# A change to a kernel

A Trainium2 kernel in raw Bass. Each change is traced through the code before it is run; then its result is given, and at the end why.

## The inputs

From the reference program:

~~~python
D_MODEL = 2048
BATCH = 1
SEQ = 512
DEPTH = 1
DN_H = 8
DN_DK = 128
DN_DV = 128
DN_CHUNK = 64
CONV_K = 5
SWA_HQ = 8
SWA_HKV = 2
SWA_HD = 128
WINDOW = 128
BLOCK = 128
ROPE_DIM = SWA_HD // 4
ROPE_THETA = 500000.0
D_FF = 4 * D_MODEL
EPS = 1e-6
DN_QK = DN_H * DN_DK
DN_V = DN_H * DN_DV
DN_CONV_CH = 2 * DN_QK + DN_V
IN_SIZES = (DN_CONV_CH, DN_V, 2 * DN_H, 2 * DN_H, SWA_HQ * SWA_HD, 2 * SWA_HKV * SWA_HD, 2 * D_MODEL)
IN_WIDTH = DN_CONV_CH + DN_V + 4 * DN_H + SWA_HQ * SWA_HD + 2 * SWA_HKV * SWA_HD + 2 * D_MODEL
kernel_name = "hybrid_deltanet_swa_adaln_block"
_drawn_inputs = setup_inputs
def setup_inputs(seed: int = 0) -> dict:
    key = jax.random.key(seed)
    ks = jax.random.split(key, 20)
    f32 = jnp.float32
    def dense(k, shape, fan_in):
        return jax.random.normal(k, shape, f32) * (fan_in ** -0.5)
    def gain(k, n):
        return 1.0 + 0.02 * jax.random.normal(k, (DEPTH, n), f32)
    x = jax.random.normal(ks[0], (BATCH, SEQ, D_MODEL), f32)
    c = jax.random.normal(ks[1], (BATCH, D_MODEL), f32)
    w_ada = dense(ks[2], (DEPTH, D_MODEL, 6 * D_MODEL), D_MODEL)
    b_ada = 0.02 * jax.random.normal(ks[3], (DEPTH, 6 * D_MODEL), f32)
    norm1_w = gain(ks[4], D_MODEL)
    w_in = dense(ks[5], (DEPTH, D_MODEL, IN_WIDTH), D_MODEL)
    conv_w = dense(ks[6], (DEPTH, CONV_K, DN_CONV_CH), CONV_K)
    dn_a_log = jnp.log(jax.random.uniform(ks[7], (DEPTH, 2, DN_H), f32, minval=1.0, maxval=16.0))
    dt = jnp.exp(jax.random.uniform(ks[8], (DEPTH, 2, DN_H), f32,
                                    minval=math.log(1e-3), maxval=math.log(1e-1)))
    dn_dt_bias = dt + jnp.log(-jnp.expm1(-dt))
    dn_out_norm_w = gain(ks[9], DN_DV)
    w_dn_proj = dense(ks[10], (DEPTH, DN_V, D_MODEL), DN_V)
    q_norm_w = gain(ks[11], SWA_HD)
    k_norm_w = gain(ks[12], SWA_HD)
    sink = jax.random.normal(ks[13], (DEPTH, SWA_HQ), f32)
    w_swa_proj = dense(ks[14], (DEPTH, SWA_HQ * SWA_HD, D_MODEL), SWA_HQ * SWA_HD)
    w_out = dense(ks[15], (DEPTH, D_MODEL, D_MODEL), D_MODEL)
    norm2_w = gain(ks[16], D_MODEL)
    w_mlp_in = dense(ks[17], (DEPTH, D_MODEL, D_FF), D_MODEL)
    w_mlp_out = dense(ks[18], (DEPTH, D_FF, D_MODEL), D_FF)
    return {"x": x, "c": c, "w_ada": w_ada, "b_ada": b_ada, "norm1_w": norm1_w, "w_in": w_in,
            "conv_w": conv_w, "dn_a_log": dn_a_log, "dn_dt_bias": dn_dt_bias,
            "dn_out_norm_w": dn_out_norm_w, "w_dn_proj": w_dn_proj, "q_norm_w": q_norm_w,
            "k_norm_w": k_norm_w, "sink": sink, "w_swa_proj": w_swa_proj, "w_out": w_out,
            "norm2_w": norm2_w, "w_mlp_in": w_mlp_in, "w_mlp_out": w_mlp_out}
def setup_inputs(seed=0):
    import zlib
    import numpy as np
    out = dict(_drawn_inputs(seed))
    spreads = {}
    factors = {'norm1_w': 7.587,
     'dn_out_norm_w': 8.0,
     'q_norm_w': 8.0,
     'k_norm_w': 8.0,
     'sink': 8.0,
     'norm2_w': 15.571}
    for name, (base, spread) in spreads.items():
        noise = np.random.default_rng([zlib.crc32(name.encode()), seed]).standard_normal(out[name].shape)
        drawn = base * np.exp(spread * noise) if base else spread * noise
        out[name] = __import__('jax').numpy.asarray(drawn.astype(out[name].dtype))
    for name, factor in factors.items():
        out[name] = (out[name] * factor).astype(out[name].dtype)
    return out
~~~

## The kernel

This version passes the check below. Parts that the changes do not touch are left out, as marked.

~~~python
import math
from contextlib import ExitStack
import concourse.bass as bass
from concourse import mybir
import numpy as np
FP32 = mybir.dt.float32
FP32R = mybir.dt.float32r
ACT = mybir.ActivationFunctionType
ALU = mybir.AluOpType
AX = mybir.AxisListType
P = 128
SEQ, D, DFF = 512, 2048, 8192
KT = D // P
HEADS, KV_HEADS = 8, 2
NCH = SEQ // P
CONV_K = 5
EPS = 1e-6
SCALE = float(P) ** -0.5
QKV_T, Z_T = 24, 8
LEVELS = 7
SBUF_END = 229344
EXP_AND_LN = 6
ROWS, COLS = 8, 256
SLOT = ROWS * COLS
SW_BODIES, DN_BODIES, Z_BODIES, OUT_BODIES = 3, 6, 2, 4
BLOCKS = D // COLS
CHUNKS = DFF // (ROWS * P)
S_ATT = 4 * (SW_BODIES + DN_BODIES + Z_BODIES)
S_DELTA = S_ATT + 2 * HEADS
S_MERGE = S_DELTA + 2 * HEADS
S_OUT = S_MERGE + 2 * BLOCKS
S_MLP = S_OUT + 4 * OUT_BODIES
N_SLOTS = S_MLP + 16 * CHUNKS
ADA_G = 6 * D // 512
ADA_A = 8
ADA_DN = ADA_A + 2 * SW_BODIES
ADA_Z = ADA_DN + DN_BODIES
C_COL, BADA, N1W, N2W, CONVW = 0, 16, 112, 128, 144
ONW, QNW, KNW, DTB, ALOG, SINK, EPSC, LNS, ONEC = 264, 265, 266, 267, 283, 299, 307, 308, 309
N_PAR = 310
SH1, SC1, GA1, SH2, SC2, GA2 = (KT * n for n in range(6))
M_IDENT, M_LE, M_GE = 0, 1, 2
M_KEEP_T, M_KEEP = 3, 5
M_LVL = 7
M_BAND, M_ROT, M_COS, M_SIN = 21, 24, 25, 29
N_MASK = 33
# ... lines 47 to 71 left out
SC_G, SC_GC, SC_BETA, SC_NBE, SC_KD, SC_EGL = range(6)
SP_G, SP_LEFT, SP_DVE_ALL, SP_ACT_ALL = 6, 7, 20, 12
def hybrid_block_kernel(nc, wstream, adastream, wsmall, xT, params, maskc, outT):
    ctx = ExitStack()
    cursor = [16512]
    def size_of(shape):
        return (4 * int(np.prod(shape[1:])) + 31) // 32 * 32
    def lasting(name, shape, dt=FP32):
        t = nc.alloc_sbuf_tensor_at(name, shape, dt, offset=cursor[0])
        cursor[0] += size_of(shape)
        return t
# ... lines 83 to 99 left out
    def phase(start=0):
        where = [phase_base + start]
        def take(name, shape, dt=FP32):
            t = nc.alloc_sbuf_tensor_at(name, shape, dt, offset=where[0])
            where[0] += size_of(shape)
            assert where[0] <= SBUF_END
            phase_end[0] = where[0]
            return t
        return take
# ... lines 109 to 130 left out
    q_raw = [r(f"q_raw{b}", [P, SEQ]) for b in range(2)]
# ... lines 132 to 144 left out
    dm = r("dm", [P, M_BAND, P])
    qkv = r("qkv", [P, 3, SEQ])
    z_s = r("z_s", [P, SEQ])
    hs = r("hs", [P, 2, 6, NCH])
# ... lines 149 to 152 left out
    bv, aT, amat, qd, Tm, Xm, Ym = ([r(f"{n}{d}", [P, NCH, P]) for d in range(2)] for n in ("bv", "aT", "amat", "qd", "Tm", "Xm", "Ym"))
# ... lines 154 to 164 left out
    bank = [ctx.enter_context(nc.psum_tensor(f"bank{n}", [P, 512], FP32)) for n in range(8)]
    def chunked(ap, n=NCH):
        return ap.rearrange("p (c n) -> p c n", c=n)
    def scratch(name, n):
        return nc.dram_tensor(name, [n, P, SEQ], FP32)
    sw_d, dn_d, z_d = scratch("sw_d", 12), scratch("dn_d", QKV_T), scratch("z_d", Z_T)
    y_d, gate_d = scratch("y_d", KT), scratch("gate_d", 2 * KT)
    def tiles_of(t, first, n=1):
        return t[bass.ds(first, n)].rearrange("a p n -> p a n")
    def sem(name):
        return ctx.enter_context(nc.semaphore(name))
    def sems(name, n=2):
        return [sem(f"{name}{b}") for b in range(n)]
    raw_full = sems("raw_full", 4)
    par_in, x_in, x_back, mask_in, sp_in, kv_in = (sem(n) for n in ("par_in", "x_in", "x_back", "mask_in", "sp_in", "kv_in"))
    stg_stored, q_in, a_stored, gst_stored = sems("stg_stored"), sems("q_in"), sems("a_stored"), sems("gst_stored")
# ... lines 181 to 191 left out
    aq_sq, aq_summed, aq_ln, aq_rinv, aq_normed, aq_turned, aq_roped, aq_step = (
        sem(n) for n in ("aq_sq", "aq_summed", "aq_ln", "aq_rinv", "aq_normed", "aq_turned", "aq_roped", "aq_step"))
# ... lines 194 to 199 left out
    exponents, decays, a_made, t_first, t_made, x_turned, x_copied = (
        sem(n) for n in ("exponents", "decays", "a_made", "t_first", "t_made", "x_turned", "x_copied"))
# ... lines 202 to 210 left out
    Y_ORDER = [*range(HEADS, KT), *range(HEADS)]
    GATE_HEADS = BLOCKS
# ... lines 213 to 216 left out
        def load(stream, s, b):
            sp.dma_start(raw[b][:, :], stream[bass.ds(s, 1)].rearrange("a p n -> (a p) n")).then_inc(raw_full[b], 16)
# ... lines 219 to 227 left out
        def load_w(s, b):
            sp.wait_ge(lo_done, s - 1)
            load(wstream, s, b)
        def load_ada(g, j):
            sp.wait_ge(ada_step, g * 16 + 4 * j - 4)
            load(adastream, g * 4 + j, 2 + j % 2)
        def load_body(i, first, g, groups):
            for j in range(4):
                load_w(i * 4 + (4 * first + 2 + j), j % 2)
                for q in range(groups * j, groups * (j + 1)):
                    load_ada(g + q // 4, q % 4)
# ... lines 239 to 249 left out
    def _(pool):
# ... lines 251 to 255 left out
        for b in range(2):
            pool.memset(xpad[b][:, :, :], 0.0).then_inc(pad_set, 1)
        pool.dma_start(sp_raw[:, :], wsmall).then_inc(sp_in, 16)
        pool.dma_start(tri[:, :, :], chunked(maskc[:, P * M_LE:P * (M_GE + 1)], 2)).then_inc(sp_in, 16)
        def store_block(dst, i, n, b):
            pool.dma_start(tiles_of(dst, i * 4 + 2 * b, 2), stg[b][:, :, :]).then_inc(stg_stored[b], 16)
            pool.wait_ge(stg_stored[b], (i + n + 1) * 16)
            pool.sem_inc(stg_free, 1)
        with pool.Fori(0, SW_BODIES) as i:
            for b in range(2):
                pool.wait_ge(evac[b], i + 2)
                store_block(sw_d, i, 0, b)
        pool.dma_start(am[:, :, :], chunked(maskc[:, P * M_BAND:], 12)).then_inc(mask_in, 16)
        pool.dma_start(a_id[:, :], maskc[:, 0:P]).then_inc(mask_in, 16)
        for n in range(KV_HEADS):
            pool.dma_start(q_raw[n][:, :], sw_d[HEADS + n]).then_inc(kv_in, 16)
            pool.dma_start(v_raw[n][:, :], sw_d[HEADS + KV_HEADS + n]).then_inc(kv_in, 16)
        with pool.Fori(0, DN_BODIES) as i:
            for b in range(2):
                pool.wait_ge(silu_done, i * 2 + b + 1)
                store_block(dn_d, i, SW_BODIES, b)
        with pool.Fori(0, Z_BODIES) as i:
            for b in range(2):
                pool.wait_ge(evac[b], i + (SW_BODIES + DN_BODIES + 2))
                store_block(z_d, i, SW_BODIES + DN_BODIES, b)
        for b in range(2):
            pool.wait_ge(aq_normed, b + 1)
            pool.dma_start(q_raw[b][:, :], sw_d[b]).then_inc(q_in[b], 16)
        pool.wait_ge(sp_dve, SP_DVE_ALL)
        pool.wait_ge(sp_act, SP_ACT_ALL)
        pool.dma_start(dm[:, :, :], chunked(maskc[:, 0:P * M_BAND], M_BAND)).then_inc(mask_in, 16)
        def load_head(h):
            for n in range(3):
                pool.dma_start(qkv[:, n:n + 1, :], tiles_of(dn_d, h + HEADS * n)).then_inc(head_in, 16)
        load_head(0)
        pool.dma_start(z_s[:, :], z_d[0]).then_inc(z_in, 16)
        def store_gates(n, b, before):
            pool.wait_ge(gate_out, n + 2)
            pool.dma_start(tiles_of(gate_d, n * 2, 2), gst[b][:, :, :]).then_inc(gst_stored[b], 16)
            pool.wait_ge(gst_stored[b], (before + 1) * 16)
            pool.sem_inc(gst_free, 1)
        def store_head(i, b):
            store_gates(i * 2 + b, b, i)
            pool.wait_ge(ao_copied, i * 2 + (b + 2))
            pool.dma_start(tiles_of(y_d, i * 2 + (HEADS + b)), a_out[b][:, :].unsqueeze(1)).then_inc(a_stored[b], 16)
            pool.wait_ge(a_stored[b], (i + 1) * 16)
            pool.sem_inc(a_free, 1)
        with pool.Fori(0, HEADS // 2 - 1) as i:
            for b in range(2):
                pool.wait_ge(aq_normed, i * 2 + KV_HEADS + b + 1)
                pool.dma_start(q_raw[b][:, :].unsqueeze(1), tiles_of(sw_d, i * 2 + 2 + b)).then_inc(q_in[b], 16)
                store_head(i, b)
        for b in range(2):
# ... lines 309 to 322 left out
        def load_gates(n, b):
            for g in range(2):
                pool.dma_start(gates[b][:, 2 * g:2 * g + 2, :], tiles_of(gate_d, n * 2 + KT * g, 2)).then_inc(gates_in[b], 16)
# ... lines 326 to 344 left out
    SPLIT_FREE = 16 * (ADA_A + 1)
    PAIRS = KT // 2
    @block.scalar
    def _(act):
        eps = par[:, EPSC:EPSC + 1]
        def load_exp_and_ln():
            act.add_instruction(mybir.InstLoadActFuncSet(name=nc.get_next_instruction_name(), act_func_set_id=EXP_AND_LN, ins=[], outs=[]))
        def split_hi(s, b):
            act.wait_ge(raw_full[b], (s - b) * 8 + SPLIT_FREE)
            act.wait_ge(slot_used, s - 1)
            act.activation(w_hi[b][:, :], raw[b][:, :], ACT.Copy).then_inc(hi_done, 1)
        def squares(n, b, tiles):
            if not isinstance(n, int) or n >= 2:
                act.wait_ge(sq_used, n - 1)
            act.activation(sq[b][:, :, :], xs[:, tiles, :], ACT.Square).then_inc(sq_done, 1)
        def inverse_root(n):
            act.wait_ge(sq_used, PAIRS * (n + 1))
            act.activation(lnb[:, :], bank[4][:, :], ACT.Ln, bias=eps, scale=1.0 / D).then_inc(ln_done, 1)
            act.wait_ge(ln_done, n + 1)
            act.activation(rstd[:, :], lnb[:, :], ACT.Exp, scale=-0.5).then_inc(rstd_done, 1)
        def norm(n, weights=False):
            shift = (SH1, SH2)[n]
            for k in range(KT):
                if weights and k in (2, 8):
                    b = k // 8
                    act.wait_ge(raw_full[b], SPLIT_FREE)
                    act.activation(w_hi[b][:, :], raw[b][:, :], ACT.Copy).then_inc(hi_done, 1)
                act.wait_ge(scaled_done, KT * n + k + 1)
                act.activation(act_hi[:, k, :], scaled[k % 4][:, :], ACT.Identity, bias=mod[:, shift + k:shift + k + 1]).then_inc(h_hi, 1)
# ... lines 374 to 384 left out
        def block_out(i, first, b, dst, func=ACT.Copy):
            act.wait_ge(slot_used, i * 4 + (4 * first + 2 * b + 2))
            for t in range(2):
                last = act.activation(dst[:, t, :], bank[2 * b + t][:, :], func)
            last.then_inc(evac[b], 1)
# ... lines 390 to 405 left out
        def inverse_rms(n, at):
            act.wait_ge(aq_summed, n + 1)
            act.activation(q_ri[:, :], bank[at][:, :], ACT.Ln, bias=eps, scale=1.0 / P).then_inc(aq_ln, 1)
            act.wait_ge(aq_ln, n + 1)
            act.activation(q_ri[:, :], q_ri[:, :], ACT.Exp, scale=-0.5).then_inc(aq_rinv, 1)
        def key_squares(n):
            if n:
                act.wait_ge(aq_summed, n)
            act.activation(q_sq[:, :], q_raw[n][:, :], ACT.Square).then_inc(aq_sq, 1)
# ... lines 415 to 417 left out
        for n in range(KV_HEADS):
            act.wait_ge(av_turned, n + 1)
            act.activation(v_tok[n][:, :, :], chunked(bank[4 + n][:, :]), ACT.Copy).then_inc(av_copied, 1)
        act.activation(e_alog[:, :], par[:, ALOG:ALOG + 16], ACT.Exp).then_inc(sp_act, 1)
        act.wait_ge(sp_summed, 1)
        act.activation(q_nrm[0:32, :], bank[6][0:32, :], ACT.Copy).then_inc(sp_act, 1)
        act.wait_ge(sp_summed, 2)
        act.activation(logits[:, :, :], chunked(bank[6][:, 0:NCH * 32]), ACT.Copy).then_inc(sp_act, 1)
        act.wait_ge(sp_act, 3)
        act.activation(e_beta[:, :, :], logits[:, :, 0:16], ACT.Exp, scale=-1.0).then_inc(sp_act, 1)
        for t in range(4 * Z_BODIES):
            first = SW_BODIES + DN_BODIES
# ... lines 430 to 435 left out
            if t == 0:
                inverse_rms(0, 4)
                act.wait_ge(sp_dve, 2)
                act.activation(a_exp[:, :, :], a_abs[:, :, :], ACT.Exp, scale=-1.0).then_inc(sp_act, 1)
                act.wait_ge(sp_act, 5)
                act.activation(a_ln[:, :, :], a_exp[:, :, :], ACT.Ln, bias=par[:, ONEC:ONEC + 1]).then_inc(sp_act, 1)
            if t == 1:
                key_squares(1)
            if t == 2:
                act.wait_ge(aq_normed, 1)
                inverse_rms(1, 4)
                act.wait_ge(cums_done, 1)
                for d in range(2):
                    act.activation(g_cum[:, :, 8 * d:8 * d + 8], chunked(bank[6][:, 64 * d:64 * d + 64])[:, :, 8 * d:8 * d + 8], ACT.Copy).then_inc(sp_act, 1)
                act.activation(g_sum[:, :, :], chunked(bank[6][:, 128:192]), ACT.Copy).then_inc(sp_act, 1)
                act.wait_ge(sp_act, 9)
                act.activation(e_cum[:, :, :], g_cum[:, :, :], ACT.Exp).then_inc(sp_act, 1)
                act.activation(e_sum[:, :, :], g_sum[:, :, :], ACT.Exp).then_inc(sp_act, 1)
                act.wait_ge(sp_dve, SP_LEFT)
                act.activation(e_left[:, :, :], g_left[:, :, :], ACT.Exp).then_inc(sp_act, 1)
        def gates_to_stage(n, b, free, at):
            act.wait_ge(slot_used, n * 2 + (S_ATT + 2))
            act.wait_ge(gst_free, free)
            for t in range(2):
                last = act.activation(gst[b][:, t, :], bank[at + t][:, :], ACT.Copy)
            last.then_inc(gate_out, 1)
        for kv in range(KV_HEADS):
            with act.Fori(0, 2) as i:
                for b in range(2):
                    h = i * 2 + (4 * kv + b)
                    act.wait_ge(q_in[b], i * 16 + (32 * kv + 16))
                    act.activation(q_sq[:, :], q_raw[b][:, :], ACT.Square).then_inc(aq_sq, 1)
                    act.wait_ge(aq_normed, h + KV_HEADS)
                    inverse_rms(h + KV_HEADS, 2)
                    split_hi(h * 2 + (S_ATT + 1), 1)
                    act.wait_ge(negated, h + 1)
                    for c in range(NCH):
                        act.activation(prob[:, c, :], prob[:, c, :], ACT.Exp, bias=s_neg[:, c:c + 1], accum_out=s_sum[:, c:c + 1]).then_inc(p_exp, 1)
                    act.wait_ge(p_step, h * 3 + 1)
                    act.activation(e_sink[:, :], s_sink[:, :], ACT.Exp).then_inc(sink_exp, 1)
                    split_hi(h * 2 + (S_ATT + 2), 0)
                    gates_to_stage(h, b, h + 1, 0)
                    act.wait_ge(ao_mm, h + 1)
                    act.wait_ge(a_free, h + 1)
                    act.activation(a_out[b][:, :], bank[4][:, :], ACT.Copy).then_inc(ao_copied, 1)
        act.wait_ge(mask_in, 48)
        load_exp_and_ln()
        with act.Fori(0, HEADS) as h:
            act.wait_ge(head_in, h * 48 + 48)
            act.wait_ge(o_summed, h + 1)
            act.activation(nsq[0][:, :], qkv[:, 0, :], ACT.Square).then_inc(qk_sq, 1)
            act.wait_ge(o_normed, h + 1)
            act.activation(nsq[1][:, :], qkv[:, 1, :], ACT.Square).then_inc(qk_sq, 1)
            for k in range(2):
                act.wait_ge(qk_sum, h * 2 + k + 1)
                act.activation(nsq[k][:, :], bank[k][:, :], ACT.Ln, bias=eps).then_inc(qk_ln, 1)
                act.wait_ge(qk_ln, h * 2 + k + 1)
                if k == 0:
                    act.activation(nsq[k][:, :], nsq[k][:, :], ACT.Exp, scale=-0.5, bias=par[:, LNS:LNS + 1]).then_inc(qk_rinv, 1)
                else:
                    act.activation(nsq[k][:, :], nsq[k][:, :], ACT.Exp, scale=-0.5).then_inc(qk_rinv, 1)
            split_hi(h * 2 + (S_DELTA + 1), 1)
            act.wait_ge(v_turned, h + 1)
            act.wait_ge(hs_set, h + 1)
            for d in range(2):
                for c in range(NCH):
                    last = act.activation(bv[d][:, c, :], bank[3][:, c * P:(c + 1) * P], ACT.Copy, scale=hs[:, d, SC_BETA, c:c + 1])
            last.then_inc(bv_done, 1)
            act.wait_ge(k_turned, h + 1)
            act.activation(k_tok[:, :, :], chunked(bank[2][:, :]), ACT.Copy).then_inc(ktok_done, 1)
            for d in range(2):
                act.wait_ge(exponents, h * 2 + d + 1)
                act.activation(aT[d][:, :, :], aT[d][:, :, :], ACT.Exp)
                act.activation(amat[d][:, :, :], amat[d][:, :, :], ACT.Exp, scale=-1.0)
                act.activation(qd[d][:, :, :], chunked(bank[2 + d][:, :]), ACT.Exp).then_inc(decays, 1)
            for d in range(2):
                act.wait_ge(x_turned, h * 2 + d + 1)
                act.activation(Xm[d][:, :, :], chunked(bank[2 + d][:, :]), ACT.Copy).then_inc(x_copied, 1)
            split_hi(h * 2 + (S_DELTA + 2), 0)
            for s in range(NCH):
                for d in range(2):
                    c = s if d == 0 else NCH - 1 - s
                    act.wait_ge(vn_mm[d], h * NCH + s + 1)
                    act.activation(vnew[d][:, :], bank[d][:, P:2 * P], ACT.Copy)
                    act.activation(vdec[d][:, :], bank[d][:, P:2 * P], ACT.Copy, scale=hs[:, d, SC_KD, c:c + 1]).then_inc(v_copied[d], 1)
            act.wait_ge(o_mm, h + 1)
            act.wait_ge(y_free, h + 1)
            act.activation(o_t[:, :], bank[2][:, :], ACT.Copy).then_inc(of_copied, 1)
            act.wait_ge(o_sum, h + 1)
            act.activation(nsq[0][:, :], o_t[:, :], ACT.Square).then_inc(o_sq, 1)
            act.wait_ge(o_summed, h + 2)
            act.activation(nsq[1][:, :], bank[0][:, :], ACT.Ln, bias=eps, scale=1.0 / P).then_inc(o_ln, 1)
            act.wait_ge(o_ln, h + 1)
            act.activation(nsq[1][:, :], nsq[1][:, :], ACT.Exp, scale=-0.5).then_inc(o_rinv, 1)
            gates_to_stage(h + GATE_HEADS, 0, h + (GATE_HEADS + 2), 4)
        split_hi(S_MERGE + 1, 1)
        act.wait_ge(y_gated, HEADS)
        for n, tile in enumerate(Y_ORDER):
            act.wait_ge(restg_in[n % 4], 16 * (n // 4 + 1))
            act.activation(y_hi[:, tile, :], restg[n % 4][:, :], ACT.Copy).then_inc(re_hi, 1)
        with act.Fori(0, BLOCKS // 2) as i:
            for b in range(2):
# ... lines 538 to 541 left out
                act.wait_ge(m_full, i * 2 + (b + 1))
                act.activation(act_hi[:, bass.ds(i * 4 + 2 * b, 2), :], gates[b][:, 0:2, :], ACT.Copy).then_inc(m_hi, 1)
        def out_block(i, b):
            split_hi(i * 4 + (S_OUT + 2 + 2 * b), 0)
            act.wait_ge(x1_done, i * 2 + (b + 3))
            squares(i * 2 + (PAIRS + b), b, bass.ds(i * 4 + 2 * b, 2))
            split_hi(i * 4 + (S_OUT + 3 + 2 * b), 1)
# ... lines 549 to 553 left out
        def mlp_in(c):
            with act.Fori(0, 2) as i:
                for b in range(2):
                    split_hi(c * 16 + i * 4 + (S_MLP + 2 + 2 * b), 0)
                    act.wait_ge(slot_used, c * 16 + i * 4 + (S_MLP + 2 * b + 2))
                    act.wait_ge(u_ready[b], c * 2 + i + 1)
                    for t in range(2):
                        last = act.activation(urelu[b][:, t, :], bank[2 * b + t][:, :], ACT.Relu)
                    last.then_inc(u_relu[b], 1)
                    act.wait_ge(u_sq, c * 4 + i * 2 + (b + 1))
                    act.activation(u_hi[:, bass.ds(i * 4 + 2 * b, 2), :], urelu[b][:, :, :], ACT.Copy).then_inc(u_high, 1)
                    split_hi(c * 16 + i * 4 + (S_MLP + 3 + 2 * b), 1)
        with act.Fori(0, CHUNKS - 1) as c:
# ... lines 567 to 574 left out
    def _(dve):
        def split_lo(s, b):
            dve.wait_ge(hi_done, s + 1)
            dve.tensor_tensor(w_lo[b][:, :], raw[b][:, :], w_hi[b][:, :].bitcast(FP32), ALU.subtract).then_inc(lo_done, 1)
        def ada_slot(g, j, acc, b, landed, free):
            dve.wait_ge(raw_full[b], landed)
            if j == 0:
                dve.wait_ge(ada_summed, free)
            for k in range(4):
                m = 4 * j + k
                src = raw[b][:, k * 512:(k + 1) * 512]
                if m == 0:
                    dve.tensor_scalar(acc[:, :], src, csilu[:, 0:1], None, ALU.mult).then_inc(ada_step, 1)
                else:
                    dve.wait_ge(ada_step, g * 16 + m)
                    dve.scalar_tensor_tensor(out=acc[:, :], in0=src, scalar=csilu[:, m:m + 1], in1=acc[:, :], op0=ALU.mult, op1=ALU.add).then_inc(ada_step, 1)
        def ada_finish(g0, g1):
            dve.wait_ge(ada_summed, g1 + 2)
            dve.tensor_tensor(mod[:, 4 * g0:4 * g1], bank[7][:, 4 * g0:4 * g1], par[:, BADA + 4 * g0:BADA + 4 * g1], ALU.add).then_inc(mod_done, 1)
        def norm(n, weights=False):
            nw, scale, shift = ((N1W, SC1, SH1), (N2W, SC2, SH2))[n]
            dve.scalar_tensor_tensor(out=gain[:, n, :], in0=mod[:, scale:scale + KT], scalar=1.0, in1=par[:, nw:nw + KT], op0=ALU.add, op1=ALU.mult).then_inc(gain_done, 1)
            dve.wait_ge(gain_done, n + 1)
            dve.wait_ge(rstd_done, n + 1)
# ... lines 599 to 622 left out
        def ada_beside(g, q):
            n, j = q // 4, q % 4
            g = g + n
            ada_slot(g, j, ada_acc[n], 2 + j % 2, (g - ADA_A) * 32 + 16 * (ADA_A + 1 + j // 2), g + (2 - n))
# ... lines 627 to 650 left out
        def kept(ins):
            n_sp[0] += 1
            ins.then_inc(sp_dve, 1)
        def normed(n, src, weight, out):
            dve.wait_ge(aq_rinv, n + 1)
            dve.scalar_tensor_tensor(out=out[:, :], in0=src[:, :], scalar=par[:, weight:weight + 1], in1=q_ri[:, :], op0=ALU.mult, op1=ALU.mult).then_inc(aq_normed, 1)
        def roped(n, out, at):
            dve.wait_ge(aq_turned, n + 1)
            q = 2 * (P // 8)
            dve.tensor_tensor(rtmp[0:q, :], bank[at][0:q, :], sin_t[0:q, :], ALU.mult).then_inc(aq_step, 1)
            dve.tensor_tensor(out[0:q, :], out[0:q, :], cos_t[0:q, :], ALU.mult).then_inc(aq_step, 1)
            dve.wait_ge(aq_step, n * 2 + 2)
            dve.tensor_tensor(out[0:q, :], out[0:q, :], rtmp[0:q, :], ALU.add).then_inc(aq_roped, 1)
        dve.wait_ge(mask_in, 32)
        for t in range(4 * Z_BODIES):
# ... lines 666 to 703 left out
        for kv in range(KV_HEADS):
            with dve.Fori(0, 2) as i:
                for b in range(2):
# ... lines 707 to 712 left out
                    for c in range(NCH):
                        lo, hi = (P if c == 0 else 0), (2 * P if c == NCH - 1 else 3 * P)
                        dve.scalar_tensor_tensor(out=prob[:, c, lo:hi], in0=bank[4 + c][:, lo:hi], scalar=SCALE, in1=am[:, lo // P:hi // P, :].rearrange("p a n -> p (a n)"), op0=ALU.mult, op1=ALU.add).then_inc(scored, 1)
                    for c in (0, NCH - 1):
                        off = 0 if c == 0 else 2 * P
# ... lines 718 to 723 left out
                    dve.wait_ge(negated, h + 1)
                    dve.tensor_scalar(s_sink[:, :], s_neg[:, :], sink, None, ALU.add).then_inc(p_step, 1)
                    split_lo(h * 2 + (S_ATT + 2), 0)
                    dve.wait_ge(sink_exp, h + 1)
                    dve.wait_ge(p_exp, h * NCH + NCH)
                    dve.tensor_tensor(s_inv[:, :], s_sum[:, :], e_sink[:, :], ALU.add).then_inc(p_step, 1)
                    dve.wait_ge(p_step, h * 3 + 2)
                    dve.reciprocal(s_inv[:, :], s_inv[:, :]).then_inc(p_step, 1)
                    dve.wait_ge(p_step, h * 3 + 3)
                    for c in range(NCH):
                        dve.tensor_scalar(prob[:, c, :], prob[:, c, :], s_inv[:, c:c + 1], None, ALU.mult).then_inc(p_ready, 1)
                    for c in range(NCH):
                        dve.wait_ge(p_turned, h * NCH + c + 1)
                        dve.tensor_copy(prob_t[:, c, :], bank[2 + c % 2][:, 0:3 * P]).then_inc(p_copied[c % 2], 1)
        dve.wait_ge(mask_in, 48)
        def every(m):
            return dm[:, m, :].unsqueeze(1).to_broadcast([P, NCH, P])
        with dve.Fori(0, HEADS) as h:
            dve.tensor_copy(hs[:, :, :, :].rearrange("p d k c -> p (d k c)"), scal[:, bass.ds(h, 1), :, :, :].rearrange("p h d k c -> p (h d k c)")).then_inc(hs_set, 1)
            for k, dst in enumerate((qn, kn)):
                dve.wait_ge(qk_rinv, h * 2 + k + 1)
                dve.tensor_tensor(dst[:, :], qkv[:, k, :], nsq[k][:, :], ALU.mult).then_inc(qk_normed, 1)
            split_lo(h * 2 + (S_DELTA + 1), 1)
            dve.wait_ge(hs_set, h + 1)
            for d in range(2):
                dve.wait_ge(gb_done, h * 2 + d + 1)
                for c in range(NCH):
                    for out, keep in ((aT[d], M_KEEP_T + d), (amat[d], M_KEEP + d)):
                        last = dve.scalar_tensor_tensor(out=out[:, c, :], in0=bank[2 + d][:, c * P:(c + 1) * P], scalar=hs[:, d, SC_GC, c:c + 1], in1=dm[:, keep, :], op0=ALU.subtract, op1=ALU.add)
                last.then_inc(exponents, 1)
            dve.wait_ge(grams, h + 1)
            for d in range(2):
                dve.wait_ge(decays, h * 2 + d + 1)
                for c in range(NCH):
                    last = dve.scalar_tensor_tensor(out=amat[d][:, c, :], in0=bank[0][:, c * P:(c + 1) * P], scalar=hs[:, d, SC_BETA, c:c + 1], in1=amat[d][:, c, :], op0=ALU.mult, op1=ALU.mult)
                last.then_inc(a_made, 1)
                dve.wait_ge(a_made, h * 4 + 2 * d + 1)
                dve.tensor_tensor(Tm[d][:, :, :], amat[d][:, :, :], every(M_LVL + d), ALU.mult).then_inc(t_first, 1)
                dve.wait_ge(t_first, h * 2 + d + 1)
                dve.tensor_tensor(Tm[d][:, :, :], every(M_IDENT), Tm[d][:, :, :], ALU.subtract).then_inc(t_made, 1)
                dve.tensor_tensor(aT[d][:, :, :], chunked(bank[1][:, :]), aT[d][:, :, :], ALU.mult)
                dve.tensor_tensor(qd[d][:, :, :], chunked(qn[:, :]), qd[d][:, :, :], ALU.mult).then_inc(a_made, 1)
            for lvl in range(1, LEVELS):
                m = lvl - 1
                for d in range(2):
                    dve.wait_ge(y_mm[d], h * 6 + m + 1)
                    dve.tensor_tensor(Ym[d][:, :, :], chunked(bank[2 + d][:, :]), every(M_LVL + 2 * lvl + 1 - d), ALU.mult).then_inc(y_masked[d], 1)
                for d in range(2):
                    dve.wait_ge(xp_mm[d], h * 6 + m + 1)
                    if lvl == 1:
                        dve.wait_ge(x_copied, h * 2 + d + 1)
                    else:
                        dve.wait_ge(x_upd[d], h * 6 + m)
                    dve.tensor_tensor(Xm[d][:, :, :], Xm[d][:, :, :], chunked(bank[d][:, :]), ALU.subtract).then_inc(x_upd[d], 1)
                    if lvl < LEVELS - 1:
                        dve.wait_ge(tp_mm[d], h * 5 + m + 1)
                        if lvl == 1:
                            dve.wait_ge(t_made, h * 2 + d + 1)
                        else:
                            dve.wait_ge(t_upd[d], h * 5 + m)
                        dve.tensor_tensor(Tm[d][:, :, :], Tm[d][:, :, :], chunked(bank[2 + d][:, :]), ALU.subtract).then_inc(t_upd[d], 1)
            split_lo(h * 2 + (S_DELTA + 2), 0)
            dve.wait_ge(bv_done, h + 1)
            for s in range(NCH):
                for d in range(2):
                    c = s if d == 0 else NCH - 1 - s
                    if s:
                        dve.wait_ge(ks_mm[d], h * 3 + s)
                        dve.scalar_tensor_tensor(out=resid[d][:, :], in0=bank[d][:, 0:P], scalar=hs[:, d, SC_NBE, c:c + 1], in1=bv[d][:, c, :], op0=ALU.mult, op1=ALU.add).then_inc(resid_done[d], 1)
                for d in range(2):
                    c = s if d == 0 else NCH - 1 - s
                    if s < NCH - 1:
# ... lines 796 to 799 left out
                        else:
                            dve.wait_ge(state_upd[d], h * 3 + s)
                            dve.scalar_tensor_tensor(out=state[d][:, :], in0=state[d][:, :], scalar=hs[:, d, SC_EGL, c:c + 1], in1=kv, op0=ALU.mult, op1=ALU.add).then_inc(state_upd[d], 1)
            dve.wait_ge(of_copied, h + 1)
            dve.tensor_tensor(o_t[:, :], bank[3][:, :], o_t[:, :], ALU.add).then_inc(o_sum, 1)
            dve.wait_ge(o_rinv, h + 1)
            dve.wait_ge(o_sum, h + 1)
# ... lines 807 to 811 left out
        for n, tile in enumerate(Y_ORDER):
            if n == 4:
                dve.wait_ge(y_free, HEADS + 1)
            dve.wait_ge(re_hi, n + 1)
            dve.tensor_tensor(y_lo[:, tile, :], restg[n % 4][:, :], y_hi[:, tile, :].bitcast(FP32), ALU.subtract).then_inc(re_lo, 1)
        with dve.Fori(0, BLOCKS // 2) as i:
            for b in range(2):
# ... lines 819 to 829 left out
                dve.wait_ge(merged[b], i + 2)
                dve.tensor_tensor(gates[b][:, 0:2, :], gates[b][:, 0:2, :], gates[b][:, 2:4, :], ALU.add).then_inc(m_full, 1)
                dve.wait_ge(m_hi, i * 2 + (b + 1))
                dve.wait_ge(m_full, i * 2 + (b + 1))
                at = bass.ds(i * 4 + 2 * b, 2)
                dve.tensor_tensor(act_lo[:, at, :], gates[b][:, 0:2, :], act_hi[:, at, :].bitcast(FP32), ALU.subtract).then_inc(m_lo, 1)
        dve.wait_ge(mod_done, 2)
        dve.wait_ge(x_back, 16)
# ... lines 838 to 849 left out
        def mlp_in(c):
            with dve.Fori(0, 2) as i:
                for b in range(2):
                    split_lo(c * 16 + i * 4 + (S_MLP + 2 + 2 * b), 0)
                    dve.wait_ge(u_relu[b], c * 2 + i + 2)
                    dve.tensor_tensor(urelu[b][:, :, :], urelu[b][:, :, :], urelu[b][:, :, :], ALU.mult).then_inc(u_sq, 1)
                    dve.wait_ge(u_sq, c * 4 + i * 2 + (b + 1))
                    dve.wait_ge(u_high, c * 4 + i * 2 + (b + 1))
                    dve.tensor_tensor(u_lo[:, bass.ds(i * 4 + 2 * b, 2), :], urelu[b][:, :, :], u_hi[:, bass.ds(i * 4 + 2 * b, 2), :].bitcast(FP32), ALU.subtract).then_inc(u_ready[b], 1)
                    split_lo(c * 16 + i * 4 + (S_MLP + 3 + 2 * b), 1)
        def mlp_out(c, i, j, split=True):
            if split:
                split_lo(c * 16 + i * 4 + (S_MLP + 10 + j), j % 2)
            dve.wait_ge(slot_used, c * 16 + i * 4 + (S_MLP + 9 + j))
            dve.wait_ge(y_added[j], c * 2 + i + 1)
            for t in range(2):
                k = i * 8 + (2 * j + t)
                tile = xs[:, bass.ds(k, 1), :].rearrange("p a n -> p (a n)")
                last = dve.scalar_tensor_tensor(out=tile, in0=bank[2 * j + t][:, :], scalar=mod[:, bass.ds(k + GA2, 1)], in1=tile, op0=ALU.mult, op1=ALU.add)
            last.then_inc(y_added[j], 1)
# ... lines 870 to 879 left out
    def _(pe):
        def slot(s, b, banks, hi, lo, k0, first, last, ready=None):
            pe.wait_ge(lo_done, s + 1)
            for k in range(ROWS):
                if ready:
                    ready(k)
                for t in range(2):
                    w = slice(k * COLS + t * P, k * COLS + (t + 1) * P)
                    pe.matmul(banks[t][:, :], w_hi[b][:, w], hi[:, k0 + k, :], start=first and k == 0, stop=False)
                    pe.matmul(banks[t][:, :], w_hi[b][:, w], lo[:, k0 + k, :], start=False, stop=False)
                    end = pe.matmul(banks[t][:, :], w_lo[b][:, w], hi[:, k0 + k, :], start=False, stop=last and k == ROWS - 1)
            end.then_inc(slot_used, 1)
        def gate_rows(n, a, z, at):
            for u in range(a, z):
                j, k = divmod(u, ROWS)
                if u == 0:
                    pe.wait_ge(gate_out, n + 1)
                if k == 0:
                    pe.wait_ge(lo_done, n * 2 + (S_ATT + j + 1))
                for t in range(2):
                    w = slice(k * COLS + t * P, k * COLS + (t + 1) * P)
                    pe.matmul(bank[at + t][:, :], w_hi[j][:, w], act_hi[:, u, :], start=u == 0, stop=False)
                    pe.matmul(bank[at + t][:, :], w_hi[j][:, w], act_lo[:, u, :], start=False, stop=False)
                    end = pe.matmul(bank[at + t][:, :], w_lo[j][:, w], act_hi[:, u, :], start=False, stop=u == KT - 1)
                if k == ROWS - 1:
                    end.then_inc(slot_used, 1)
        def ada_sum(g, acc):
            pe.wait_ge(ada_step, g * 16 + 16)
            for j in range(4):
                last = pe.matmul(bank[7][:, bass.ds(g * 4 + j, 1)], acc[:, j * P:(j + 1) * P], ones[:, 0:1], start=True, stop=True)
            last.then_inc(ada_summed, 1)
        def sum_squares(n, b, start=False, stop=False):
            pe.wait_ge(sq_done, n + 1)
            for t in range(2):
                mm = pe.matmul(bank[4][:, :], ones[:, :], sq[b][:, t, :], start=start and t == 0, stop=stop and t == 1)
            mm.then_inc(sq_used, 1)
# ... lines 916 to 924 left out
        def projections(first, bodies, g, groups):
            with pe.Fori(0, bodies) as i:
                for b in range(2):
                    pe.wait_ge(evac[b], i + (first + 1))
                    for j in range(2):
                        def ready(k):
                            if first == 0 and b == 0:
                                pe.wait_ge(h_lo, ROWS * j + k + 1)
                        slot(i * 4 + (4 * first + 2 * b + j), j, bank[2 * b:2 * b + 2], act_hi, act_lo, ROWS * j, j == 0, j == 1, ready)
                for n in range(groups):
                    ada_sum(i * groups + (g + n), ada_acc[n])
        projections(0, SW_BODIES, ADA_A, 2)
        projections(SW_BODIES, DN_BODIES, ADA_DN, 1)
        def square_sum(n, at):
            pe.wait_ge(aq_sq, n + 1)
            pe.matmul(bank[at][:, :], ones[:, :], q_sq[:, :], start=True, stop=True).then_inc(aq_summed, 1)
        def partners(n, q, at):
            pe.wait_ge(aq_normed, n + 1)
            pe.matmul(bank[at][:, :], rot_m, q[:, :], start=True, stop=True).then_inc(aq_turned, 1)
# ... lines 944 to 983 left out
        for b in range(2):
            pe.wait_ge(evac[b], SW_BODIES + DN_BODIES + Z_BODIES + 1)
        pe.wait_ge(mod_done, 2)
        for kv in range(KV_HEADS):
# ... lines 988 to 1017 left out
        ident = dm[:, M_IDENT, :]
        def part(t, c):
            return t[:, c * P:(c + 1) * P]
        with pe.Fori(0, HEADS) as h:
# ... lines 1022 to 1029 left out
            gate_rows(h + GATE_HEADS, 1, 7, 4)
            pe.wait_ge(qk_normed, h * 2 + 2)
            for c in range(NCH):
                last = pe.transpose(part(bank[2], c), part(kn, c), ident)
            last.then_inc(k_turned, 1)
            for c in range(NCH):
                pe.matmul(part(bank[0], c), part(kn, c), part(kn, c), start=True, stop=True)
            for c in range(NCH):
                last = pe.matmul(part(bank[1], c), part(kn, c), part(qn, c), start=True, stop=True)
            last.then_inc(grams, 1)
            gate_rows(h + GATE_HEADS, 7, 9, 4)
            pe.wait_ge(hs_set, h + 1)
            for d in (0, 1):
                pe.wait_ge(ktok_done, h + 1)
                for c in range(NCH):
                    last = pe.matmul(part(bank[2 + d], c), hs[:, d, SC_G, c:c + 1].to_broadcast([P, P]), dm[:, M_LE + d, :], start=True, stop=True)
                last.then_inc(gb_done, 1)
            gate_rows(h + GATE_HEADS, 9, 11, 4)
            for d in range(2):
                pe.wait_ge(t_made, h * 2 + d + 1)
                for c in range(NCH):
                    last = pe.transpose(part(bank[2 + d], c), Tm[d][:, c, :], ident)
                last.then_inc(x_turned, 1)
                gate_rows(h + GATE_HEADS, (11, 13)[d], (13, 14)[d], 4)
            for lvl in range(1, LEVELS):
                m = lvl - 1
                for d in range(2):
                    if lvl == 1:
                        pe.wait_ge(x_copied, h * 2 + d + 1)
                    else:
                        pe.wait_ge(x_upd[d], h * 6 + m)
                        pe.wait_ge(t_upd[d], h * 5 + m)
                    for c in range(NCH):
                        last = pe.matmul(part(bank[2 + d], c), amat[d][:, c, :], Xm[d][:, c, :], start=True, stop=True)
                    last.then_inc(y_mm[d], 1)
                if lvl == 1:
                    pe.wait_ge(a_made, h * 4 + 4)
                for d in range(2):
                    pe.wait_ge(y_masked[d], h * 6 + m + 1)
                    for c in range(NCH):
                        last = pe.matmul(part(bank[d], c), Tm[d][:, c, :], Ym[d][:, c, :], start=True, stop=True)
                    last.then_inc(xp_mm[d], 1)
                    if lvl < LEVELS - 1:
                        for c in range(NCH):
                            last = pe.matmul(part(bank[2 + d], c), Ym[d][:, c, :], Tm[d][:, c, :], start=True, stop=True)
                        last.then_inc(tp_mm[d], 1)
            for s in range(NCH):
                for d in range(2):
                    c = s if d == 0 else NCH - 1 - s
                    if s:
                        pe.wait_ge(state_upd[d], h * 3 + s)
                        pe.matmul(bank[d][:, 0:P], part(kn, c), state[d][:, :], start=True, stop=True).then_inc(ks_mm[d], 1)
                for d in range(2):
                    c = s if d == 0 else NCH - 1 - s
# ... lines 1084 to 1086 left out
                    else:
                        pe.wait_ge(bv_done, h + 1)
                        pe.wait_ge(x_upd[d], h * 6 + 6)
                        rhs = bv[d][:, c, :]
                    pe.matmul(bank[d][:, P:2 * P], Xm[d][:, c, :], rhs, start=True, stop=True).then_inc(vn_mm[d], 1)
                if s == 0:
                    gate_rows(h + GATE_HEADS, 14, 15, 4)
# ... lines 1094 to 1110 left out
                def ready(k):
                    if b == 0:
                        pe.wait_ge(re_lo, ROWS * j + k + 1)
                for j in range(2):
                    slot(i * 4 + (S_MERGE + 2 * b + j), j, bank[4 * b + 2 * j:4 * b + 2 * j + 2], y_hi, y_lo, ROWS * (1 - j), True, True, ready)
        def out_block(i, b):
            pe.wait_ge(x1_done, i * 2 + (b + 1))
            def ready(k):
                if b == 0 and k % 2 == 0:
                    pe.wait_ge(m_lo, (ROWS * j + k) // 2 + 1)
            for j in range(2):
                slot(i * 4 + (S_OUT + 2 * b + j), j, bank[2 * b:2 * b + 2], act_hi, act_lo, ROWS * j, j == 0, j == 1, ready)
# ... lines 1123 to 1138 left out
                        def ready(k):
                            if b == 0:
                                pe.wait_ge(h_lo, KT + ROWS * j + k + 1)
# ... lines 1142 to 1147 left out
                    def ready(k):
                        if j == 0 and k % 2 == 0:
                            pe.wait_ge(u_ready[(k // 2) % 2], c * 2 + (k // 4 + 2))
                    slot(c * 16 + i * 4 + (S_MLP + 8 + j), j % 2, bank[2 * j:2 * j + 2], u_hi, u_lo, 0, True, True, ready)
    ctx.close()
def _slots(w, k0, c0):
    part = w[k0:k0 + ROWS * P, c0:c0 + COLS]
    return part.reshape(ROWS, P, COLS).transpose(1, 0, 2).reshape(P, SLOT)
def _column(v):
    return np.asarray(v).reshape(-1, P).T
# ... lines 1158 to 1161 left out
    def put(w, k0, c0):
        out[at[0]] = _slots(w, k0, c0)
        at[0] += 1
    def columns(w, c0, c1):
        for c in range(c0, c1, COLS):
            for k in range(0, w.shape[0], ROWS * P):
                put(w, k, c)
# ... lines 1169 to 1182 left out
def kernel(x, c, w_ada, b_ada, norm1_w, w_in, conv_w, dn_a_log, dn_dt_bias, dn_out_norm_w,
# ... lines 1184 to 1186 left out
    def row(v, n):
        return np.broadcast_to(np.asarray(v, np.float32).reshape(1, n), (P, n))
# ... lines 1189 to 1205 left out
    args = [nc.dram_tensor(n, a.shape, mybir.dt.from_np(a.dtype), kind="ExternalInput").ap() for n, a in arrays.items()]
    args.append(nc.dram_tensor("out_0_dram", (D, SEQ), FP32, kind="ExternalOutput").ap())
# ... lines 1208 to 1211 left out
~~~

## The check

Each version is built for the chip and then run in the instruction-level simulator with its race detector on. The run must end, and the outputs must be finite and agree with the reference within bounds. A version can fail by a data race, a semaphore race, a deadlock, NaN or inf, wrong values, a read of memory that it has not written, or a refusal by the build. The simulator fills memory that was never written with NaN and refuses most reads of bytes that still belong to an earlier tile. The race detector takes semaphore waits and drains, with what follows from them, as order. Queue order serves between TensorE's matmuls and transposes, except in the row-tile case below; on another engine it does not order a compute instruction's write after an earlier compute instruction's read, whatever the distance. It also counts as data races, when nothing orders them, two engines on one PSUM bank and 32-partition quadrant, reads included; two matmuls from different row tiles of one tiling mode into one bank and quadrant; and two Pool instructions in which different Q7 cores both read or both write the same 16 partitions, the cores being counted from each operand's start partition. A wait on an engine's compute instruction covers its earlier compute instructions. Most reads of SBUF or PSUM bytes last written under another tensor's name are refused, padding included.

## Change 1, to the kernel above

~~~diff
--- before.py
+++ after.py
@@ -274,13 +274,13 @@
             for b in range(2):
                 pool.wait_ge(silu_done, i * 2 + b + 1)
                 store_block(dn_d, i, SW_BODIES, b)
-        with pool.Fori(0, Z_BODIES) as i:
+        for i in range(Z_BODIES):
             for b in range(2):
                 pool.wait_ge(evac[b], i + (SW_BODIES + DN_BODIES + 2))
                 store_block(z_d, i, SW_BODIES + DN_BODIES, b)
-        for b in range(2):
-            pool.wait_ge(aq_normed, b + 1)
-            pool.dma_start(q_raw[b][:, :], sw_d[b]).then_inc(q_in[b], 16)
+                if i == 0:
+                    pool.wait_ge(aq_normed, b + 1)
+                    pool.dma_start(q_raw[b][:, :], sw_d[b]).then_inc(q_in[b], 16)
         pool.wait_ge(sp_dve, SP_DVE_ALL)
         pool.wait_ge(sp_act, SP_ACT_ALL)
         pool.dma_start(dm[:, :, :], chunked(maskc[:, 0:P * M_BAND], M_BAND)).then_inc(mask_in, 16)
@@ -504,13 +504,15 @@
             act.wait_ge(k_turned, h + 1)
             act.activation(k_tok[:, :, :], chunked(bank[2][:, :]), ACT.Copy).then_inc(ktok_done, 1)
             for d in range(2):
-                act.wait_ge(exponents, h * 2 + d + 1)
-                act.activation(aT[d][:, :, :], aT[d][:, :, :], ACT.Exp)
-                act.activation(amat[d][:, :, :], amat[d][:, :, :], ACT.Exp, scale=-1.0)
-                act.activation(qd[d][:, :, :], chunked(bank[2 + d][:, :]), ACT.Exp).then_inc(decays, 1)
+                act.wait_ge(exponents, h * 4 + d + 1)
+                act.activation(amat[d][:, :, :], amat[d][:, :, :], ACT.Exp, scale=-1.0).then_inc(decays, 1)
+            for d in range(2):
+                act.activation(qd[d][:, :, :], chunked(bank[2 + d][:, :]), ACT.Exp)
+                act.wait_ge(exponents, h * 4 + d + 3)
+                act.activation(aT[d][:, :, :], aT[d][:, :, :], ACT.Exp).then_inc(decays, 1)
             for d in range(2):
                 act.wait_ge(x_turned, h * 2 + d + 1)
-                act.activation(Xm[d][:, :, :], chunked(bank[2 + d][:, :]), ACT.Copy).then_inc(x_copied, 1)
+                act.activation(Xm[d][:, :, :], chunked(bank[6 + d][:, :]), ACT.Copy).then_inc(x_copied, 1)
             split_hi(h * 2 + (S_DELTA + 2), 0)
             for s in range(NCH):
                 for d in range(2):
@@ -745,22 +747,27 @@
                 dve.tensor_tensor(dst[:, :], qkv[:, k, :], nsq[k][:, :], ALU.mult).then_inc(qk_normed, 1)
             split_lo(h * 2 + (S_DELTA + 1), 1)
             dve.wait_ge(hs_set, h + 1)
+            def exponents_of(out, d, keep):
+                for c in range(NCH):
+                    last = dve.scalar_tensor_tensor(out=out[:, c, :], in0=bank[2 + d][:, c * P:(c + 1) * P], scalar=hs[:, d, SC_GC, c:c + 1], in1=dm[:, keep, :], op0=ALU.subtract, op1=ALU.add)
+                last.then_inc(exponents, 1)
             for d in range(2):
                 dve.wait_ge(gb_done, h * 2 + d + 1)
-                for c in range(NCH):
-                    for out, keep in ((aT[d], M_KEEP_T + d), (amat[d], M_KEEP + d)):
-                        last = dve.scalar_tensor_tensor(out=out[:, c, :], in0=bank[2 + d][:, c * P:(c + 1) * P], scalar=hs[:, d, SC_GC, c:c + 1], in1=dm[:, keep, :], op0=ALU.subtract, op1=ALU.add)
-                last.then_inc(exponents, 1)
+                exponents_of(amat[d], d, M_KEEP + d)
             dve.wait_ge(grams, h + 1)
             for d in range(2):
-                dve.wait_ge(decays, h * 2 + d + 1)
+                dve.wait_ge(decays, h * 4 + d + 1)
                 for c in range(NCH):
                     last = dve.scalar_tensor_tensor(out=amat[d][:, c, :], in0=bank[0][:, c * P:(c + 1) * P], scalar=hs[:, d, SC_BETA, c:c + 1], in1=amat[d][:, c, :], op0=ALU.mult, op1=ALU.mult)
                 last.then_inc(a_made, 1)
-                dve.wait_ge(a_made, h * 4 + 2 * d + 1)
+                dve.wait_ge(a_made, h * 4 + d + 1)
                 dve.tensor_tensor(Tm[d][:, :, :], amat[d][:, :, :], every(M_LVL + d), ALU.mult).then_inc(t_first, 1)
                 dve.wait_ge(t_first, h * 2 + d + 1)
                 dve.tensor_tensor(Tm[d][:, :, :], every(M_IDENT), Tm[d][:, :, :], ALU.subtract).then_inc(t_made, 1)
+            for d in range(2):
+                exponents_of(aT[d], d, M_KEEP_T + d)
+            for d in range(2):
+                dve.wait_ge(decays, h * 4 + d + 3)
                 dve.tensor_tensor(aT[d][:, :, :], chunked(bank[1][:, :]), aT[d][:, :, :], ALU.mult)
                 dve.tensor_tensor(qd[d][:, :, :], chunked(qn[:, :]), qd[d][:, :, :], ALU.mult).then_inc(a_made, 1)
             for lvl in range(1, LEVELS):
@@ -1048,9 +1055,10 @@
             for d in range(2):
                 pe.wait_ge(t_made, h * 2 + d + 1)
                 for c in range(NCH):
-                    last = pe.transpose(part(bank[2 + d], c), Tm[d][:, c, :], ident)
+                    last = pe.transpose(part(bank[6 + d], c), Tm[d][:, c, :], ident)
                 last.then_inc(x_turned, 1)
                 gate_rows(h + GATE_HEADS, (11, 13)[d], (13, 14)[d], 4)
+            pe.wait_ge(decays, h * 4 + 4)
             for lvl in range(1, LEVELS):
                 m = lvl - 1
                 for d in range(2):
~~~

### Trace

1. The hunks.
- Pool: the Z store loop is unrolled. The `q_raw[b]` reload (`aq_normed`, `q_in[b]`) moves behind `store_block(z_d, 0, ..., b)`.
- ScalarE: `Exp` of `amat` comes first, then `qd[d]` (reading `bank[2 + d]`) and `aT[d]`. `exponents` and `decays` count four per head. The `Xm` copy reads `bank[6 + d]`.
- VectorE: the new `exponents_of` serves `amat` early and `aT` late, both reading `bank[2 + d]`. The `decays` and `a_made` counts are renumbered.
- TensorE: the `Tm` transposes write `bank[6 + d]`. `pe.wait_ge(decays, h * 4 + 4)` is added before the levels.

2. Pool stores. With 3 + 6 bodies before, `evac[b]` waits are 11 (i = 0) and 12 (i = 1). The `stg_stored[b]` waits are (0+9+1)·16 = 160 and 176. Both equal the `Fori` values, and `tiles_of(z_d, i * 4 + 2 * b, 2)` gives tiles 0, 2, 4, 6 of 8.

3. Can the early `aq_normed` wait close a cycle? Pool now blocks on `aq_normed` 1 after store (0,0) and on 2 after store (0,1). ScalarE's loop has t = 0..7. `inverse_rms(0, 4)` sits at t = 0 and `inverse_rms(1, 4)` at t = 2, and each feeds `normed`. `store_block` runs `pool.sem_inc(stg_free, 1)` before the new wait, so only the i = 1 stores are held, and they need `evac` 12. The ScalarE evacuation lines and the VectorE loop body are left out, so the t at which each block leaves is not printed. The printed lines show no cycle.

4. The `q_raw[b]` overwrite. Its earlier readers are `key_squares(b)` and `normed`. `normed` waits `aq_rinv`, which follows `aq_summed` and then `aq_sq`. `pool.wait_ge(aq_normed, b + 1)` is kept directly before the DMA and covers both readers. `sw_d[b]` was stored and awaited through `stg_stored` earlier on Pool.

5. Counts per head.

| Semaphore | Value and event, offsets from 4h |
|---|---|
| `exponents` | +1, +2: `amat[0]`, `amat[1]`; +3, +4: `aT[0]`, `aT[1]` |
| `decays` | +1, +2: `amat` Exp; +3, +4: `aT[0]`, `aT[1]` Exp |
| `a_made` | +1, +2: `amat` product; +3, +4: `qd` product |

ScalarE waits `exponents` 1,2,3,4 at h = 0, 13..16 at h = 3, and 29..32 at h = 7. VectorE waits `decays` on the same values and `a_made` on 4h+1 and 4h+2. TensorE's unchanged `a_made, h * 4 + 4` is still the last `qd` product. Each semaphore has one incrementing engine, so each value names one instruction.

6. Cycle check among the three engines. TensorE raises `gb_done` and `grams`, and VectorE makes `exponents` +1, +2. ScalarE then gives `decays` +1, +2, and VectorE gives `t_made` and `exponents` +3, +4. ScalarE gives `decays` +3, +4 before waiting on `x_turned`, which needs only `t_made`. TensorE's new wait on `decays` +4 is met next. Every wait has an upstream producer that does not depend on it.

7. Banks 6 and 7. A transpose into PSUM from SBUF `Tm` and a ScalarE read of PSUM are legal. The first read follows the write through `x_turned`. For h ≥ 1, the previous head's copy is covered by `pe.wait_ge(x_copied, h * 2 + d + 1)` at level 1 of head h−1. For h = 0:
- Bank 7's printed reader `ada_finish` is covered by `pe.wait_ge(mod_done, 2)`.
- `prob` scoring on `bank[4 + c]` and ScalarE's small-projection reads of bank 6 precede, on their queues, `t_made` and `ktok_done`, which TensorE waits on.
- `gate_rows(..., 4)` uses banks 4 and 5 only.

Part of TensorE's head loop is left out. On the printed lines these banks are ordered.

8. TensorE's level-1 overwrite of `bank[2 + d]`. Its late readers are ScalarE's `qd` Exp and VectorE's `exponents_of(aT[d])`. `decays` 4h+4 is raised by ScalarE's last `aT` Exp, which covers both `qd` Exps and follows `exponents` 4h+4. The added wait closes both. `amat[d]` as a matmul operand is covered by `t_made`, and the bank 1 overwrite by `a_made, h * 4 + 4`.

9. Who reads `bank[2]` between `gb_done` and that wait? ScalarE's stream at h = 0:
- `wait exponents 1`; Exp `amat[0]` → `decays` 1
- `wait exponents 2`; Exp `amat[1]` → `decays` 2
- `act.activation(qd[0], chunked(bank[2]), ACT.Exp)`, with no wait in front
- `wait exponents 3`; Exp `aT[0]` → `decays` 3

VectorE's stream:
- `wait decays 1`, work on bank 0 and `Tm[0]`
- `wait decays 2`, work on `Tm[1]`
- `exponents_of(aT[0], 0, ...)`, four reads of `bank[2][:, c * P:(c + 1) * P]` → `exponents` 3

Both read all 128 partitions of bank 2.

10. Is the `qd[0]` read ordered before VectorE's? VectorE's latest knowledge of ScalarE is `decays` 2, raised by the instruction before the `qd[0]` read. The first increment covering that read is `decays` 3, and `dve.wait_ge(decays, h * 4 + d + 3)` comes after both `exponents_of(aT...)` calls. No order in this direction.

11. Is it ordered after? ScalarE's last wait before the read is `exponents` 2, which covers only the `amat` passes. `act.wait_ge(exponents, h * 4 + d + 3)` stands one line below the read. The two accesses are therefore unordered. The old code had this wait above the `qd` read, covering both VectorE passes over the bank.

12. The d = 1 pair. `qd[1]` reads bank 3 after ScalarE has waited `exponents` 3 only. `exponents_of(aT[1])` reads bank 3 and raises 4. VectorE begins it right after raising 3, which is when ScalarE runs the `aT[0]` Exp and then the `qd[1]` Exp. This pair is unordered too and close in time. At h = 3 the values are 14/15 and 15/16, and at h = 7 they are 30/31 and 31/32, with the same gap.

13. Does read against read count? The check counts two engines on one PSUM bank and quadrant, reads included. The Trainium skill, PSUM — Partial Sum Buffer, states that a ScalarE read beside a VectorE read of one bank and quadrant raises the collision error and can return wrong data.

14. Remaining places. VectorE's product on `aT[d]` and `qd[d]` waits `decays` 4h+d+3, which covers both Exps. The in-place `aT` Exp waits for its producer. VectorE's later rewrite of `aT` follows `gb_done` of the new head, after TensorE's earlier reads. The operands of all these instructions are unchanged in kind.

15. Weighing. The counts, the new banks and the overwrite of banks 2 and 3 close on printed lines. A Pool cycle in the Z phase would come earlier, but no printed line supports it. The unordered ScalarE and VectorE reads of bank 2, then bank 3, exist on every schedule from head 0 onward. The forecast is a data race reported as a PSUM bank conflict between the `qd[d]` Exp and `exponents_of(aT[d], ...)`.

Verdict before the run: it fails with a data race (chance of passing: 4 in 100).

### Result

The version failed with a data race.

~~~text
PsumBankConflict: PSUM bank conflict (core 0): DVE READ(bank2) and the earlier Activation READ(bank2) both use PSUM bank 2, partitions 0-31, and nothing orders them: the earlier instruction is Activation instruction #272 and engine DVE is only synchronized with Activation instructions through #271.
Prior Instruction I-1519 : ACT Activation out=[dt.float32@qd0_143_set:[[512, 128], [1, 512]]] in=[dt.float32@bank2_set:[[512, 128], [1, 512]], 0, 1, 0] func=ActivationFunctionType.Exp 
Current Instruction I-3378 : DVE TensorScalarPtr out=[dt.float32@aT0_139_set:[[512, 128], [1, 128]]] in=[dt.float32@bank2_set:[[512, 128], [1, 128]], dt.float32@hs_131_set+4:[[48, 128], [1, 1]], dt.float32@dm_128_set+384:[[2688, 128], [1, 128]]] op0=AluOpType.subtract reverse0=False op1=AluOpType.add reverse1=False apply_transpose=False is_tensor_scalar_addr=False is_scalar_tensor_tensor=True is_tensor_tensor_scan=False negate_second_output=False 
~~~

## Trying a fix

Steps 9 to 12 found it: Activation #272 is the `qd[0]` Exp on bank 2, DVE is synchronized only through #271, the `decays` 2 Exp, and I-3378 is `exponents_of(aT[0])`. The `exponents` wait must precede the `qd[d]` read, which also cures bank 3.

~~~diff
--- before.py
+++ after.py
@@ -508,6 +508,6 @@
                 act.activation(amat[d][:, :, :], amat[d][:, :, :], ACT.Exp, scale=-1.0).then_inc(decays, 1)
             for d in range(2):
+                act.wait_ge(exponents, h * 4 + d + 3)
                 act.activation(qd[d][:, :, :], chunked(bank[2 + d][:, :]), ACT.Exp)
-                act.wait_ge(exponents, h * 4 + d + 3)
                 act.activation(aT[d][:, :, :], aT[d][:, :, :], ACT.Exp).then_inc(decays, 1)
             for d in range(2):
~~~

Each `qd[d]` read now follows VectorE's last pass over `bank[2 + d]`, and TensorE's wait on `decays` 4h+4 still covers both before the overwrite. No count changes. VectorE raises `exponents` +3 and +4 without waiting for `decays` +3, so no cycle arises. The remaining risk lies in left-out users of banks 6 and 7 and in the moved Pool wait; no printed line shows a fault there. Chance of passing: 89 in 100.

The patched version passed the check.

The pass confirms that moving the `exponents` wait above the `qd[d]` Exp orders the bank 2 and bank 3 reads under the check; the patched version was not run on a chip. It cures the fault and keeps the split passes, the new banks and the Pool change. What it gives up is the freedom of each `qd[d]` Exp to start before `exponents_of(aT[d], ...)` has finished. The `exponents` wait is one cure, not the only one: the opposite order, with an increment on each `qd[d]` Exp and a VectorE wait for it before `exponents_of(aT[d], ...)`, would order the same reads.

## Why change 1 failed

The deciding rule is the check's own: two engines on one PSUM bank and quadrant need an order, reads included. Before the change, `act.wait_ge(exponents, h * 2 + d + 1)` protected the `qd` line, since that increment came after both VectorE passes over the bank.

A chip would be exposed too (not run): the Trainium skill, PSUM — Partial Sum Buffer, reports that overlapping ScalarE and VectorE reads of one bank and quadrant raise the collision error and mostly return wrong data.

The trace in hindsight. Steps 9 to 11 decided it. One clause of step 3 is false: the i = 0, b = 1 store, which waits for `evac[1]` 11, also stands behind the wait for `aq_normed` 1, so not only the i = 1 stores are held. The message names only bank 2; the patched version lacks the bank 3 race of step 12 too, as `qd[1]` there waits for `exponents` 4h+4. Step 3 (a Pool cycle through `aq_normed`) and step 7 (banks 6 and 7) rested on left-out lines. The patched version keeps all those lines unchanged and passes, which settles these doubts for the simulator.

To carry over. When one engine's reads of a PSUM bank are split or moved later, list every other engine's access to that bank and quadrant and check that waits order the two, in either direction; a wait at the instruction that consumes the SBUF result is not enough when the bank access stands before it. Two engines that read one bank and quadrant need an order as much as a writer and a reader on two engines do.
